# Three residual blocks with recurrent, attention, mLSTM and Fourier token mixing

A Trainium2 kernel in Tile, and a series of changes to it. Each change is traced through the code, then its result is given.

The kernel runs three residual blocks over 1024 tokens of width 1024, each a token mixer followed by a feed-forward part. The operands of `mm3` are split into a high and a low float32r part, and it adds three products of them in PSUM. In the third block `feats` projects gates and z, `states` builds the chunk states `C`, `weights` builds the intra-chunk weights, `heads` combines both directions into `H`, and `fourier` transforms z. Python generators interleave these pieces, with `FF`, `FW` and `FE` setting how many steps run after each unit of `heads`. PSUM tiles come from tag `a` (one bank) and tag `b` (two banks), large SBUF tiles from tag `x`, and Tile orders slot reuse and the accesses of different engines.

## The inputs

The reference program's inputs, by name, type and shape:

~~~text
x: float32 [1, 1024, 1024]
even_w_in: float32 [1, 1024, 2048]
even_b_in: float32 [1, 2048]
even_conv_w: float32 [1, 31, 512]
even_conv_b: float32 [1, 512]
even_cnorm_g: float32 [1, 512]
even_cnorm_b: float32 [1, 512]
even_lru_conv_w: float32 [1, 4, 512]
even_lru_conv_b: float32 [1, 512]
even_w_a: float32 [1, 8, 64, 64]
even_b_a: float32 [1, 512]
even_w_x: float32 [1, 8, 64, 64]
even_b_x: float32 [1, 512]
even_lru_lambda: float32 [1, 512]
even_w_out: float32 [1, 1024, 1024]
odd_w_qkv: float32 [1, 1024, 3072]
odd_lambda_q1: float32 [1, 64]
odd_lambda_k1: float32 [1, 64]
odd_lambda_q2: float32 [1, 64]
odd_lambda_k2: float32 [1, 64]
odd_subln_g: float32 [1, 128]
odd_w_out: float32 [1, 1024, 1024]
mix_ln_g: float32 [2, 1024]
mix_ln_b: float32 [2, 1024]
ffn_w_gate: float32 [2, 1024, 2816]
ffn_w_up: float32 [2, 1024, 2816]
ffn_w_down: float32 [2, 2816, 1024]
ffn_ln_g: float32 [2, 1024]
ffn_ln_b: float32 [2, 1024]
c_2: float32 [1, 1024]
w_ada_2: float32 [1, 1024, 6144]
b_ada_2: float32 [1, 6144]
w_in_2: float32 [1, 1024, 2064]
b_gate_2: float32 [1, 16]
mlstm_norm_w_2: float32 [1, 512]
w_out_2: float32 [1, 1024, 1024]
ln1_g_2: float32 [1, 1024]
ln1_b_2: float32 [1, 1024]
w_ff1_2: float32 [1, 1024, 4096]
b_ff1_2: float32 [1, 4096]
w_ff2_2: float32 [1, 4096, 1024]
b_ff2_2: float32 [1, 1024]
ln2_g_2: float32 [1, 1024]
ln2_b_2: float32 [1, 1024]
~~~

## The kernel

This version passes the check below. Parts that the changes do not touch are left out, as marked.

~~~python
import math
from contextlib import ExitStack
import numpy as np
import concourse.bass as bass
import concourse.tile as tile
from concourse import mybir
from concourse.masks import make_identity
F32 = mybir.dt.float32
F32R = mybir.dt.float32r
BF16 = mybir.dt.bfloat16
AF = mybir.ActivationFunctionType
ALU = mybir.AluOpType
AX = mybir.AxisListType
P = 128
S = 1024
D = 1024
KT = D // P
NTT = S // P
H512 = 512
EPS = 1e-5
DN_ALPHA = 4.0 ** 0.25
ALPHA2 = 2.0 ** 0.25
LAMBDA_INIT = 0.8 - 0.6 * math.exp(-0.3)
NF1 = 2816 // P
NF2 = 4096 // P
NEG = -1.0e30
LATE = 0
L2 = 2
DV = 1
LEAD = 2
FA, FB, FC = (4, 4, 3, 3, 3, 3, 2, 2), (4, 4, 4, 4, 1, 2, 2, 2), (2, 2, 2, 2, 1, 1, 1, 1)
ND2 = (2,) * 8
TS, TS0, TSM, T2 = True, False, True, 3
SE, SO, S2, S3, S4 = 1, 0, 1, 0, 1
NC1 = 0
EY = 2
W0 = 0
HA = 1
FF = (2, 2, 2, 2, 2, 2, 1, 1, 2, 1, 1, 2, 1, 1, 2, 1)
FW = (0, 0, 0, 0, 0, 0, 1, 1, 1, 1, 1, 1, 1, 1, 0, 0)
FE = (1, 1, 1, 1, 1, 1, 1, 1, 1, 1, 1, 1, 1, 1, 1, 1)
AF0, AS = 8, (0, 0, 0)
ME, MO = (0, 1, 2), (1, 0, 2)
NMV, N2 = 0, 1
LE, LO = 2, 2
LV, LF, TV, TF = 6, 4, 5, 3
COLS = {}
_n = 0
for _name, _w in (
    ("b_in", 16), ("conv_w", 124), ("conv_b", 4), ("cnorm_g", 4), ("cnorm_b", 4),
    ("lconv_w", 16), ("lconv_b", 4), ("b_a", 4), ("b_x", 4), ("lam", 4),
    ("subln_g", 1), ("b_ff1", 32), ("norm_w", 4), ("lqk", 4),
    ("c", 8), ("b_ada", 16), ("mix_g0", 8), ("mix_b0", 8), ("ffn_g0", 8), ("ffn_b0", 8), ("mix_g1", 8),
    ("mix_b1", 8),
):
    COLS[_name] = _n
    _n += _w
NCOL = _n
ROWS = ["mix_g0", "mix_b0", "ffn_g0", "ffn_b0", "mix_g1", "mix_b1", "ffn_g1", "ffn_b1",
        "ln1_g", "ln1_b", "ln2_g", "ln2_b", "b_ff2", "b_gate"] + [f"ada{m}" for m in range(6)]
def half(h):
    return slice(h * H512, (h + 1) * H512)
def blk(i):
    return slice(i * P, (i + 1) * P)
class Feat:
    def __init__(self, net):
        self.net, self.halves = net, [None, None]
    def __getitem__(self, h):
        if self.halves[h] is None:
            self.halves[h] = self.net.x16("xh"), self.net.x16("xl")
        return self.halves[h]
    def rows(self, k, i):
        hi, lo = self[i // 4]
        return hi[:, k, blk(i % 4)], lo[:, k, blk(i % 4)]
class Net:
    def __init__(self, ctx, tc, A):
# ... lines 77 to 79 left out
        pool = lambda name, bufs, **k: ctx.enter_context(tc.tile_pool(name=name, bufs=bufs, **k))
# ... lines 81 to 90 left out
        self.ident = self.cst.tile([P, P], F32, name="ident")
        make_identity(nc, self.ident)
        self.col = self.cst.tile([P, NCOL], F32, name="col")
        nc.sync.dma_start(self.col, A["cols"])
        self.ones = self.cst.tile([P, P], F32, name="ones")
        nc.gpsimd.memset(self.ones, 1.0)
        self.mhalf = self.cst.tile([P, 8], F32, name="mhalf")
        nc.gpsimd.memset(self.mhalf, -0.5)
    def name(self, s):
        self.n += 1
        return f"{s}_{self.n}"
    def c(self, name, i=0):
        k = COLS[name] + i
        return self.col[:, k:k + 1]
    def u(self, name, shape=(P, D), dt=F32):
        return self.up.tile(list(shape), dt, tag="u", name=self.name(name))
    def x16(self, name, shape=(P, KT, H512), dt=F32R):
        return self.xp.tile(list(shape), dt, tag="x", name=self.name(name))
    def small(self, name, w):
        return self.mp.tile([P, w], F32, tag=f"s{w}", name=self.name(name), bufs=16 if w <= 2 else (6 if w <= 8 else (2 if w > 16 else 1)))
    def tmp(self, name, bufs=3):
        return self.mp.tile([P, H512], F32, tag="t512", name=self.name(name), bufs=bufs)
    def pa(self, name):
        return self.psa.tile([P, H512], F32, tag="a", name=self.name(name))
    def pb(self, name):
        return self.psb.tile([P, D], F32, tag="b", name=self.name(name))
    def split(self, hi, lo, src):
        self.nc.scalar.copy(hi, src)
        self.nc.vector.tensor_sub(lo, src, hi.bitcast(F32))
    def raw(self, src, shape=(P, D)):
        r = self.rp.tile(list(shape), F32, tag="raw", name=self.name("raw"))
        self.nc.sync.dma_start(r, src)
        return r
    def wpair(self, r, shape=(P, D), pool=False):
        if pool:
            hi, lo = self.u("wh", shape, F32R), self.u("wl", shape, F32R)
        else:
            hi = self.wp.tile(list(shape), F32R, tag="w", name=self.name("wh"))
            lo = self.wp.tile(list(shape), F32R, tag="w", name=self.name("wl"))
        self.split(hi, lo, r)
        return hi, lo
    def weight(self, src, shape=(P, KT, P), pool=False):
        return self.wpair(self.raw(src, shape), shape, pool)
    def mm3(self, out, l, r, first, last):
        mm = self.nc.tensor.matmul
        mm(out, l[0], r[0], start=first, stop=False)
        mm(out, l[0], r[1], start=False, stop=False)
        mm(out, l[1], r[0], start=False, stop=last)
    def feat_steps(self, out, w, x, h):
        for k in range(KT):
            self.mm3(out, (w[0][:, k, :], w[1][:, k, :]),
                     (x[h][0][:, k, :], x[h][1][:, k, :]), k == 0, k == KT - 1)
            if k % 2:
                yield
    def feat(self, out, w, x, h):
        for _ in self.feat_steps(out, w, x, h):
            pass
    def gb(self, g, b):
        t = []
        for n in (g, b):
            r = ROWS.index(n)
            t.append(self.u("gb"))
            self.nc.sync.dma_start(t[-1], self.A["rows"][r:r + 1, :].to_broadcast([P, D]))
        return t
    def rsqrt(self, out, var, scale, eps):
        nc = self.nc
        nc.gpsimd.tensor_scalar(out, var, scale, eps, op0=ALU.mult, op1=ALU.add)
        nc.gpsimd.tensor_tensor(out, out, self.mhalf[:, :out.shape[-1]], op=ALU.pow)
    def stats(self, t, n):
        nc = self.nc
        parts = (n + H512 - 1) // H512
        st = self.mp.tile([P, parts, 6], F32, tag=f"bn{parts}", name=self.name("st"), bufs=6)
        for j in range(parts):
            nc.vector.bn_stats(st[:, j, :], t[:, j * H512:min(n, (j + 1) * H512)])
        mv = self.small("mv", 2)
        nc.vector.bn_aggr(mv, st)
        rs = self.small("rs", 1)
        self.rsqrt(rs, mv[:, 1:2], 1.0, EPS)
        return mv, rs
    def sum_of(self, t):
        a = self.sums[id(t)] = self.small("sum", 1)
        return a
    def ln_stats(self, t):
# ... lines 174 to 181 left out
        junk = self.mp.tile([P, D], BF16, tag="t512", name=self.name("junk"), bufs=3)
        nc.scalar.activation(junk, t, AF.Square, bias=nm, accum_out=sq)
        self.rsqrt(rs, sq, 1.0 / D, EPS)
        self.moments[id(t)] = nm, rs, -1.0
    def ln_apply(self, t, gb=None, eng=None, out=None, acc=False, on_dve=False):
        nc = self.nc
        o = t if out is None else out
        mu, rs, sign = self.moments.pop(id(t))
        if gb is not None and eng is None:
            nc.vector.scalar_tensor_tensor(o, t, mu, gb[0], op0=ALU.subtract if sign > 0 else ALU.add, op1=ALU.mult)
            nc.vector.scalar_tensor_tensor(o, o, rs, gb[1], op0=ALU.mult, op1=ALU.add,
                                           accum_out=self.sum_of(o) if acc else None)
        elif on_dve:
            nc.vector.tensor_scalar(o, t, mu, rs, op0=ALU.subtract if sign > 0 else ALU.add, op1=ALU.mult)
        else:
            nm = self.small("nm", 1)
            nc.gpsimd.tensor_scalar(nm, mu, -sign, rs, op0=ALU.mult, op1=ALU.mult)
            nc.scalar.activation(o, t, AF.Identity, bias=nm, scale=rs)
            if gb is not None:
                eng[0].tensor_mul(o, o, gb[0])
                eng[1].tensor_add(o, o, gb[1])
    def pipe(self, stages, tiles=range(NTT)):
        n = len(tiles)
        for t in range(n + max(lag for lag, _ in stages)):
            for lag, f in stages:
                if 0 <= t - lag < n:
                    f(tiles[t - lag])
    def to_feat(self, t, i, x, g=None, b=None, nd=4, small=False):
        nc = self.nc
        if small:
            ps = [self.pa("tr") for _ in range(2)]
            pk = [ps[k // 4][:, blk(k % 4)] for k in range(KT)]
        else:
            p = self.pb("tr")
            pk = [p[:, blk(k)] for k in range(KT)]
        for k in range(KT):
            nc.tensor.transpose(pk[k], t[:, blk(k)], self.ident)
        if g is not None:
            f = self.u("f", (P, KT, P))
            for k in range(KT):
# ... lines 222 to 224 left out
                else:
                    nc.scalar.activation(f[:, k, :], pk[k], AF.Identity, bias=b[:, k:k + 1],
                                         scale=g[:, k:k + 1])
        else:
# ... lines 229 to 231 left out
    def cols(self, name, n=KT):
        k = COLS[name]
        return self.col[:, k:k + n]
    def load_w_out(self, src, k0):
        w = self.x16("woh", (P, 4, D)), self.x16("wol", (P, 4, D))
        for k in range(4):
            r = self.raw(src[:, k0 + k, :])
            self.split(w[0][:, k, :], w[1][:, k, :], r)
        return w
    def y_tile(self):
        y = self.u("y", (P, 2, 4, P), F32R)
        return y[:, 0], y[:, 1]
    def rows_half(self, p, y, w, h, first=True):
        for k in range(4):
            self.mm3(p, (y[0][:, k, :], y[1][:, k, :]),
                     (w[0][:, k, half(h)], w[1][:, k, half(h)]), first and k == 0, k == 3)
    def rows_out(self, y, w):
        p = self.pb("yo")
        for h in range(2):
            self.rows_half(p[:, half(h)], y, w, h)
        return p
    def softplus_small(self, out, y, w, z):
# ... lines 254 to 263 left out
    def mixer_even(self, xr, xn, start):
# ... lines 265 to 286 left out
        ca = self.cst.tile([P, 8], F32, name="ca")
        nc.vector.tensor_scalar_mul(ca[:, 0:4], sp, 8.0)
        nc.vector.tensor_scalar_mul(ca[:, 4:8], sp, -8.0)
        def proj(t, evac):
            w = self.weight(A["w_in0"][t])
            for h in range(2):
                p = self.pa("pi")
                self.feat(p, w, x, h)
                evac(p, h)
# ... lines 296 to 302 left out
            def gate(p, h):
                nc.scalar.activation(g[:, half(h)], p, AF.Sigmoid, bias=self.c("b_in", 4 + c))
            def val(p, h):
                nc.vector.scalar_tensor_tensor(g[:, half(h)], p, self.c("b_in", c), g[:, half(h)],
                                               op0=ALU.add, op1=ALU.mult)
# ... lines 308 to 325 left out
        def r_proj(c):
            rec = recs[c] = self.u("rec")
            def evr(p, h):
                nc.scalar.activation(rec[:, half(h)], p, AF.Identity, bias=self.c("b_in", 12 + c))
            proj(12 + c, evr)
# ... lines 331 to 354 left out
            def evg(p, h):
                nc.scalar.activation(g[:, half(h)], p, AF.Gelu_apprx_tanh, bias=self.c("b_in", 8 + c))
# ... lines 357 to 377 left out
        def rows_b(p, i, last):
            for h in range(2):
                for c in range(4):
                    self.mm3(p[:, half(h)], (yb[c][0][:, blk(i)], yb[c][1][:, blk(i)]),
                             (wb[0][:, c, half(h)], wb[1][:, c, half(h)]), c == 0, last and c == 3)
        def prod_b(i):
            p = self.pb("yo")
            rows_b(p, i, True)
            nc.vector.scalar_tensor_tensor(xr[i], xr[i], DN_ALPHA, p, op0=ALU.mult, op1=ALU.add)
        ys, st = {}, {}
        norm, feat = self.mixer_end(xr, xn, "mix_g0", "mix_b0")
        def prep0(i):
            p = self.pa("pt")
            for c in range(4):
                nc.tensor.transpose(p[:, blk(c)], co[c][:, blk(i)], self.ident)
            mv, rs = self.stats(p, H512)
            t = st[i] = self.tmp("t")
            nc.vector.tensor_scalar(t, p, mv[:, 0:1], rs, op0=ALU.subtract, op1=ALU.mult)
# ... lines 396 to 405 left out
        def prod_ab(i):
            p, y = self.pb("yo"), ys.pop(i)
            rows_b(p, i, False)
            for h in range(2):
                self.rows_half(p[:, half(h)], y, wa, h, False)
            nc.vector.scalar_tensor_tensor(xr[i], xr[i], DN_ALPHA, p, op0=ALU.mult, op1=ALU.add,
                                           accum_out=self.sum_of(xr[i]) if SE else None)
        def prod_a(i):
            p = self.rows_out(ys.pop(i), wa)
            nc.vector.scalar_tensor_tensor(xr[i], xr[i], 1.0, p, op0=ALU.mult, op1=ALU.add,
                                           accum_out=self.sum_of(xr[i]) if SE else None)
# ... lines 417 to 425 left out
    def mixer_end(self, xr, xn, g, b):
        def norm(i):
            self.ln_stats(xr[i])
            self.ln_apply(xr[i])
        def feat(i):
            self.to_feat(xr[i], i, xn, self.cols(g), self.cols(b), small=TSM)
        return norm, feat
    def affine(self, xr, g, b):
        gb = self.gb(g, b)
        for t in xr:
            self.nc.vector.tensor_mul(t, t, gb[0])
            self.nc.vector.tensor_add(t, t, gb[1])
            yield
    def down_tile(self, i, hs, ws):
        p = self.pb("dn")
        for j, (hh, hl) in enumerate(hs):
            for h in range(2):
                self.mm3(p[:, half(h)], (hh[:, blk(i)], hl[:, blk(i)]),
                         (ws[j][0][:, half(h)], ws[j][1][:, half(h)]),
                         j == 0, j == len(hs) - 1)
        return p
    def until(self, gen):
        for r in gen:
            if r is not None:
                return r
# ... lines 451 to 457 left out
        def start():
            f = next(calls)
            begun.setdefault(f, front(f))
            next(begun[f])
            for _ in range(next(shares)):
                next(begin, None)
# ... lines 464 to 491 left out
        def down(i):
            if i == 4:
                for gen in rest:
                    self.until(gen)
            add(i, self.down_tile(i, *ready), True)
# ... lines 497 to 517 left out
        def add(i, p, last):
            nc.vector.scalar_tensor_tensor(xr[i], xr[i], 1.0 if done[i] else DN_ALPHA, p, op0=ALU.mult, op1=ALU.add,
                                           accum_out=self.sum_of(xr[i]) if last else None)
            done[i] = True
# ... lines 522 to 526 left out
        def norm(i):
            self.ln_stats(xr[i])
            self.ln_apply(xr[i])
        def feat(i):
            if i == 0:
                st["gb"] = self.gb(g, b)
            self.to_feat(xr[i], i, x, self.cols(g), self.cols(b), small=TS0)
            self.nc.vector.tensor_mul(xr[i], xr[i], st["gb"][0])
            self.nc.vector.tensor_add(xr[i], xr[i], st["gb"][1])
        return [(TV, lambda i: after(i, x)), (TF, feat), (1, norm)], x
    def odd_start(self):
        nc, A = self.nc, self.A
        self.spill = self.dram.tile([S, D], F32, name="spill")
# ... lines 540 to 550 left out
        self.nlam = self.cst.tile([P, 1], F32, name="nlam")
        nc.vector.tensor_sub(self.nlam, ex[:, 1:2], ex[:, 0:1])
        nc.vector.tensor_scalar_add(self.nlam, self.nlam, -LAMBDA_INIT)
    def v_weights(self, pair):
        return [self.weight(self.A["w_v"][pair, :, 4 * j:4 * j + 4, :], (P, 4, 2 * P)) for j in range(2)]
    def v_tile(self, x, w, v, i):
        p = self.pa("pv")
        for k in range(KT):
            self.mm3(p[:, :256], x.rows(k, i),
                     (w[k // 4][0][:, k % 4, :], w[k // 4][1][:, k % 4, :]), k == 0, k == KT - 1)
            if k % 4 == 3:
                yield
        self.nc.scalar.copy(v[i // 4][:, i % 4, :], p[:, :256])
    def odd_after(self, xr):
        st = {}
        def after(i, x):
            if i == 0:
                self.odd_start()
                st["w"] = self.v_weights(0)
                st["v"] = self.v0 = [self.u("v", (P, 4, 2 * P)) for _ in range(2)]
            self.nc.sync.dma_start(self.spill[blk(i), :], xr[i])
            for _ in self.v_tile(x, st["w"], st["v"], i):
                pass
        return after
    def mixer_odd(self, x, xr, xn, start):
        nc, A = self.nc, self.A
        spill, nlam = self.spill, self.nlam
        od = self.dram.tile([S, D], F32, name="od")
# ... lines 579 to 617 left out
        def vals(pair, part):
            if part == 0:
                vals.w = self.v_weights(pair)
                vt[pair] = [self.u("v", (P, 4, 2 * P)) for _ in range(2)]
            for i in range(4 * part, 4 * part + 4):
                yield from self.v_tile(x, vals.w, vt[pair], i)
# ... lines 624 to 711 left out
        def o_prod(i):
            p = self.rows_out(otile.pop(i), out["w"])
            nc.vector.scalar_tensor_tensor(xr[i], xr[i], 1.0, p, op0=ALU.mult, op1=ALU.add,
                                           accum_out=self.sum_of(xr[i]) if SO else None)
# ... lines 716 to 728 left out
                def filler(hd=hd):
                    if hd < 7:
                        yield from qk(hd + 1)
                    if hd < 6:
                        yield from vals(hd // 2 + 1, hd % 2)
                    else:
                        for _ in last:
                            yield
# ... lines 737 to 755 left out
    def ada(self):
        nc, A = self.nc, self.A
        self.mod = self.cst.tile([P, 16], F32, name="mod")
        self.modd = self.dram.tile([6, D], F32, name="modd")
        ca = self.cst.tile([P, KT], F32, name="cact")
        c0 = COLS["c"]
        nc.scalar.activation(ca, self.col[:, c0:c0 + KT], AF.Silu)
        for m in range(6):
# ... lines 764 to 780 left out
            else:
# ... lines 782 to 784 left out
                r = self.rp.tile([P, D], F32, tag="raw", name=self.name("raw"))
# ... lines 786 to 789 left out
    def mod_row(self, m):
        r = self.u("mrow")
        self.nc.sync.dma_start(r, self.modd[m:m + 1, :].to_broadcast([P, D]))
        return r
    def b2_tail(self, xr):
        nc, A = self.nc, self.A
        self.spill2 = self.dram.tile([S, D], F32, name="spill2")
        st, x = {}, Feat(self)
        def norm1(i):
            if i == 0:
                st["gb"] = self.gb("ffn_g1", "ffn_b1")
            self.ln_apply(xr[i], st["gb"], acc=True)
            nc.sync.dma_start(self.spill2[blk(i), :], xr[i])
        def norm2(i):
            self.ln_apply(xr[i], on_dve=N2)
        def feat(i):
            if i == 0:
                st["w"] = self.v2_weights(0)
                self.v1 = []
            self.to_feat(xr[i], i, x, self.mod[:, 8:16], self.mod[:, 0:8], ND2[i], TS)
        def vals(i):
            self.v2_tile(x, st["w"], i, 0)
        stats = lambda i: self.ln_stats(xr[i])
        return [(1, stats), (L2, stats), (LV, vals), (LF, feat), (1, norm1), (L2, norm2)], x
    def v2_weights(self, q):
        return [self.weight(self.A["w_v2"][q, :, 4 * j:4 * j + 4, :], (P, 4, 2 * P)) for j in range(2)]
    def v2_tile(self, x, w, i, q):
        p = self.pa("pv")
        for k in range(KT):
            self.mm3(p[:, :256], x.rows(k, i),
# ... lines 820 to 831 left out
    def block2_mix(self, x):
        nc, A = self.nc, self.A
        spill, v1 = self.spill2, self.v1
        ogd = self.dram.tile([4, P, S], F32, name="ogd")
        zd = self.dram.tile([4, P, S], F32, name="zd")
        yfd = self.dram.tile([4, P, S], F32, name="yfd")
        def vv(j, h):
            n = 4 * j + h
            return v1[n // 7][:, n % 7, :]
        gr = self.u("gr")
        w = self.weight(A["w_g2"], (P, KT, 40))
        for h in range(2):
            p = self.pa("pg")
            for k in range(KT):
                self.mm3(p[0:40, :], (w[0][:, k, :], w[1][:, k, :]),
                         (x[h][0][:, k, :], x[h][1][:, k, :]), k == 0, k == KT - 1)
            nc.scalar.copy(gr[0:40, half(h)], p[0:40, :])
        wv = self.v2_weights(1)
        self.v2_tile(x, wv, 0, 1)
# ... lines 851 to 853 left out
        def s64():
            k = next(n64)
            return gt_[:, k // 2, 64 * (k % 2):64 * (k % 2) + 64]
        g0 = self.small("g0", 16)
        r13 = ROWS.index("b_gate")
        nc.sync.dma_start(g0, A["rows"][r13:r13 + 1, 0:16].to_broadcast([P, 16]))
        pt = self.pa("pt")
        for i in range(NTT):
            nc.tensor.transpose(pt[:, 40 * i:40 * i + 40], gr[0:40, blk(i)], self.ident[0:40, 0:40])
        p3 = pt[:, 0:320].rearrange("p (t g) -> p t g", g=40)
        gi, gf, ex, y, lw, sp, gz = (s64() for _ in range(7))
        nc.vector.tensor_tensor(f3(gi), p3[:, :, 0:8], g0[:, 0:8].unsqueeze(1).to_broadcast([P, 8, 8]), op=ALU.add)
        nc.vector.tensor_tensor(f3(gf), p3[:, :, 32:40], g0[:, 8:16].unsqueeze(1).to_broadcast([P, 8, 8]), op=ALU.add)
        nc.vector.tensor_scalar_mul(y, gf, -1.0)
        nc.vector.tensor_tensor(y, y, gf, op=ALU.min)
# ... lines 869 to 877 left out
        RI, RF = self.u("RI"), self.u("RF")
        for src, dst in ((gf, RF), (gi, RI)):
# ... lines 880 to 883 left out
            nc.gpsimd.tensor_copy(f3(zb)[:, :, 4:8], f3(src)[:, :, 4:8])
            p = self.pb("pz")
            for c in range(8):
                nc.tensor.matmul(p[0:8, blk(c)], f3(zf)[:, c, :], self.ident, start=True, stop=False)
# ... lines 888 to 893 left out
        B, M = self.u("B"), self.u("M")
        ST = self.u("ST")
# ... lines 896 to 903 left out
        nc.gpsimd.tensor_copy(ch(mk)[:, 1:8, 0:1], ch(B)[:, 0:7, P - 1:P])
        nc.vector.tensor_tensor_scan(M[0:8, :], mk[0:8, :], ST[0:8, :], 0.0, op0=ALU.add, op1=ALU.max)
        mp = self.small("mprev", 8)
        nc.vector.memset(mp[0:8, 0:1], 0.0)
# ... lines 908 to 910 left out
        for t, src, sign in ((pw, RF, 1.0), (pm, M, -1.0)):
            nc.scalar.mul(t[0:8, :], src[0:8, :], sign)
            nc.vector.scalar_tensor_tensor(t[32:40, :], src[0:8, :], sign, t[0:8, :].bitcast(F32),
                                           op0=ALU.mult, op1=ALU.subtract)
# ... lines 915 to 923 left out
        TM = [self.u("TM", (P, 8, P)) for _ in range(2)]
        sm, sw = self.u("sm", (P, 8, P), F32R), self.u("sw", (P, 4, P), F32R)
        cm = self.u("cm")
        def proj_steps(t, evac):
            w = self.weight(A["w_in2"][t])
            for h in range(2):
                p = self.pa("pi")
                self.feat(p, w, x, h)
                evac(p, h)
                yield
        def proj(t, evac):
            for _ in proj_steps(t, evac):
                pass
        kq = [self.u("kq") for _ in range(4)]
        kT, qT = kq[:2], kq[2:]
        def kq_proj(t):
            proj(t, lambda p, h: nc.scalar.mul(kq[t][:, half(h)], p, 0.125 if t >= 2 else 1.0))
        self.v2_tile(x, wv, 7, 1)
        kq_proj(0)
# ... lines 943 to 953 left out
        mask = cm[:, 0:256].rearrange("p (d t) -> p d t", d=2)
        nc.sync.dma_start(mask, A["mask"])
        nc.sync.dma_start(cm[:, 256:512].rearrange("p (a b) -> p a b", a=2), A["dft_c"])
        CC, SS = cm[:, 256:384], cm[:, 384:512]
        z3 = cm[:, 512:1024].rearrange("p (g t) -> p g t", g=4)
        nc.gpsimd.memset(z3, 0.0)
        kq_proj(2)
        for src, t in ((ST, TM[0]), (STr, TM[1])):
            p = self.pb("ptm")
            for j in range(8):
                nc.tensor.transpose(p[:, blk(j)], src[:, blk(j)], self.ident)
            nc.scalar.copy(t, p.rearrange("p (j g) -> p j g", g=P))
        tm = lambda d, j, q, r: TM[d][:, j, 32 * q + r:32 * q + r + 1]
        kq_proj(3)
        pd = self.pa("pd")
        dcol = self.small("dcol", 32)
        for g in range(4):
            nc.tensor.matmul(pd[:, 8 * g:8 * g + 8], sw[0:8, g, :].bitcast(F32), dec[0:8, :], start=True, stop=True)
        nc.vector.tensor_copy(dcol, pd[:, 0:32])
        qs, ktok, C = [], [], []
        for pr in range(2):
            p = self.pb("pk")
            for j in range(8):
                nc.tensor.transpose(p[:, blk(j)], kT[pr][:, blk(j)], self.ident)
            t = self.u("ktok", (P, 8, P))
            nc.scalar.copy(t, p.rearrange("p (j g) -> p j g", g=P))
            ktok.append(t)
        for g in range(4):
            d, pr = g // 2, g % 2
            rows = slice(64 * d, 64 * d + 40)
            p = self.pb("pw")
            for h in range(2):
                nc.tensor.matmul(p[:, half(h)], sw[rows, g, :], pw[rows, half(h)], start=True, stop=True)
            t = self.u("qs")
            nc.vector.tensor_mul(t, p, qT[pr])
            qs.append(t)
        C = [self.u("C", (P, 7, P + 1)) for _ in range(4)]
        def states():
            for c in range(7):
                for g in range(4):
                    d, pr = g // 2, g % 2
                    cs = C[g]
                    j = 7 - c if d else c
                    p = self.pb("pc")[:, 0:H512]
                    kw = self.small("kw", P)
                    for e in range(2):
                        r = 2 * g + e
                        nc.vector.tensor_scalar(kw[:, 64 * e:64 * e + 64], ktok[pr][:, j, 64 * e:64 * e + 64],
                                                tm(d, j, 2, r), None, op0=ALU.mult)
                        nc.tensor.matmul(p[64 * e:64 * e + 64, 0:P + 1], kw[:, 64 * e:64 * e + 64],
                                         vv(j, 2 * pr + e), start=True, stop=True)
                    if c == 0:
                        nc.scalar.copy(cs[:, 0, :], p[:, 0:P + 1])
                    else:
                        nc.vector.scalar_tensor_tensor(cs[:, c, :], cs[:, c - 1, :],
                                                       dcol[:, 8 * g + c:8 * g + c + 1],
                                                       p[:, 0:P + 1], op0=ALU.mult, op1=ALU.add)
                    yield
        zs = self.small("zs", 8)
        def feats():
            for g in range(4):
                def evo(p, h):
                    t = self.tmp("og")
                    nc.scalar.activation(t, p, AF.Sigmoid)
                    nc.scalar.mul(t, t, self.c("norm_w", g))
                    nc.sync.dma_start(ogd[g, :, half(h)], t)
                yield from proj_steps(8 + g, evo)
            for gs in ((0,), (1,), (2, 3)):
                ws_ = [self.weight(A["w_in2"][4 + g]) for g in gs]
                for h in range(2):
                    for g, w in zip(gs, ws_):
                        p, z = self.pa("pi"), self.tmp("z")
                        self.feat(p, w, x, h)
                        nc.scalar.activation(z, p, AF.Identity, accum_out=zs[:, 2 * g + h:2 * g + h + 1])
                        nc.sync.dma_start(zd[g, :, half(h)], z)
                        yield (g, h) == (3, 0)
        H = {}
        def weights(pr, e, dst):
            es = slice(64 * e, 64 * e + 64)
            for d in range(2):
                r = 4 * d + 2 * pr + e
                rows = slice(64 * d, 64 * d + 40)
                t = dst[d]
                for h in range(2):
                    p = self.pa("pmb")
                    nc.tensor.matmul(p, sm[rows, r, :], pm[rows, half(h)], start=True, stop=True)
                    for j in range(4):
                        nc.vector.scalar_tensor_tensor(t[:, blk(4 * h + j)], p[:, blk(j)], tm(d, 4 * h + j, 0, r),
                                                       mask[:, d, :], op0=ALU.add, op1=ALU.add)
                nc.scalar.activation(t, t, AF.Exp)
                yield
            for h in range(2):
                p = self.pa("ps")
                for j in range(4):
                    b = blk(4 * h + j)
                    nc.tensor.matmul(p[:, blk(j)], kT[pr][es, b], qT[pr][es, b], start=True, stop=True)
                for d in range(2):
                    nc.vector.tensor_mul(dst[d][:, half(h)], dst[d][:, half(h)], p)
                yield
        def heads(pr, ws):
            hp = H[pr] = [self.u("H", (P, 4, 2 * P)) for _ in range(2)]
            for j in range(8):
                for e in range(2):
                    es = slice(64 * e, 64 * e + 64)
                    p3 = self.pa("pn").rearrange("p (d v) -> p d v", d=2)
                    for d in range(2):
                        g, c = 2 * d + pr, 7 - j if d else j
                        o = p3[:, d, 0:P + 1]
                        nc.tensor.matmul(o, ws[e][d][:, blk(j)], vv(j, 2 * pr + e), start=True, stop=(c == 0))
                        if c > 0:
                            nc.tensor.matmul(o, qs[g][es, blk(j)], C[g][es, c - 1, :], start=False, stop=True)
                    dn = self.small("dn", 2)
                    for d in range(2):
                        r = 32 + 4 * d + 2 * pr + e
                        nc.vector.scalar_tensor_tensor(dn[:, d:d + 1], p3[:, d, P:P + 1], -1.0,
                                                       TM[d][:, j, r:r + 1], op0=ALU.mult, op1=ALU.max)
                    nc.vector.tensor_max(dn, dn, p3[:, :, P])
                    nc.vector.reciprocal(dn, dn)
                    o = hp[j // 4][:, j % 4, e * P:(e + 1) * P]
                    if HA:
                        nc.scalar.mul(o, p3[:, 0, 0:P], dn[:, 0:1])
                    else:
                        nc.vector.tensor_scalar_mul(o, p3[:, 0, 0:P], dn[:, 0:1])
                    nc.vector.scalar_tensor_tensor(o, p3[:, 1, 0:P], dn[:, 1:2], o, op0=ALU.mult, op1=ALU.add)
                    yield
        def fold(gs):
            for g in gs:
                za, zb = self.tmp("za"), self.tmp("zb")
                nc.sync.dma_start(za, zd[g, :, 0:512])
                nc.sync.dma_start(zb, zd[g, :, 512:1024])
                t = zz[g]
                nc.vector.tensor_add(t[:, 0, 1:], za[:, 1:512], zb[:, 511:0:-1])
                nc.vector.tensor_sub(t[:, 1, 1:], za[:, 1:512], zb[:, 511:0:-1])
                nc.gpsimd.tensor_copy(t[:, 0, 0:1], za[:, 0:1])
                nc.gpsimd.memset(t[:, 1, 0:1], 0.0)
                nc.gpsimd.tensor_copy(z3[:, g, 0:1], zb[:, 0:1])
        def fourier():
            for q in range(4):
                for a, m in ((0, CC), (1, SS)):
                    p = self.pa("pu")
                    for g in range(4):
                        last = not (a == 1 and q == 0)
                        nc.tensor.matmul(p[:, blk(g)], zz[g][:, a, blk(q)], m, start=True, stop=last)
                        if not last:
                            nc.tensor.matmul(p[:, blk(g)], z3[:, g, :], CC, start=False, stop=True)
                    self.split(u4(q, 0)[:, a, :], u4(q, 1)[:, a, :], p)
                    yield
            acc2 = [self.pb("pf") for _ in range(2)]
            acc = [acc2[g // 2][:, half(g % 2)] for g in range(4)]
            for q in range(4):
                dt = self.weight(A["dft_t"][q], (P, 2, H512))
                for g in range(4):
                    for a in range(2):
                        self.mm3(acc[g], (u4(q, 0)[:, a, blk(g)], u4(q, 1)[:, a, blk(g)]),
                                 (dt[0][:, a, :], dt[1][:, a, :]), q == 0 and a == 0, q == 3 and a == 1)
                    yield
            zt = self.small("zt", 4)
            nc.vector.tensor_reduce(zt.unsqueeze(2), zs.rearrange("p (g h) -> p g h", h=2), axis=AX.X, op=ALU.add)
            p0 = self.pa("p0")
            for g in range(4):
                nc.tensor.matmul(p0[:, g:g + 1], CC, zt[:, g:g + 1], start=True, stop=True)
            for g in range(4):
                p, y = acc[g], self.tmp("y")
                nc.vector.tensor_copy(y[:, 0:1], p0[:, g:g + 1])
                nc.scalar.copy(y[:, 1:512], p[:, 0:511])
                nc.sync.dma_start(yfd[g, :, 0:512], y)
                y = self.tmp("y")
                nc.scalar.copy(y[:, 0:1], p[:, 511:512])
                nc.vector.tensor_copy(y[0:64, 1:], p[64:128, 510::-1])
                nc.vector.tensor_copy(y[64:128, 1:], p[0:64, 510::-1])
                nc.scalar.copy(y[0:1, 1:], p[0:1, 510::-1])
                nc.scalar.copy(y[64:65, 1:], p[64:65, 510::-1])
                nc.sync.dma_start(yfd[g, :, 512:1024], y)
                yield
        sg, ws = states(), None
        for free in feats():
            for _ in range(2):
                next(sg, None)
            if free:
                for _ in sg:
                    pass
                sc = self.x16("sc", (P, 4, D), F32)
                ws = [[sc[:, 2 * e + d, :] for d in range(2)] for e in range(2)]
                wg = (s_ for e in range(2) for s_ in weights(0, e, ws[e]))
                zq = self.x16("zq", (P, 4, D), F32)
                zz = [zq[:, g, :].rearrange("p (a t) -> p a t", a=2) for g in range(4)]
                for _ in range(W0):
                    next(wg, None)
                fold(range(2))
            elif ws:
                for _ in range(4):
                    next(wg, None)
        fold(range(2, 4))
        for _ in wg:
            pass
        uv = [self.x16("uv", (P, 4, D)) for _ in range(2)]
        u4 = lambda q, l: uv[l][:, q, :].rearrange("p (a c) -> p a c", a=2)
        fg = fourier()
        ws1 = [[zq[:, 2 * e + d, :] for d in range(2)] for e in range(2)]
        wg = (s_ for e in range(2) for s_ in weights(1, e, ws1[e]))
        for n, _ in enumerate(heads(0, ws)):
            for _ in range(FF[n]):
                next(fg, None)
            for _ in range(FW[n]):
                next(wg, None)
        for _ in wg:
            pass
        ys, w = {}, []
        def gather(i):
            oy = self.u("oy", (P, 2, 4, P))
            nc.sync.dma_start(oy[:, 0], ogd[:, :, blk(i)].rearrange("h p t -> p h t"))
            nc.sync.dma_start(oy[:, 1], yfd[:, :, blk(i)].rearrange("h p t -> p h t"))
            yf = self.y_tile()
            self.split(*yf, oy[:, 1])
            ys[i] = [yf, oy, None]
        def prod_f(i):
            p, y = self.pb("yo"), ys[i][0]
            ys[i][2] = p
            for h in range(2):
                for k in range(4):
                    self.mm3(p[:, half(h)], (y[0][:, k, :], y[1][:, k, :]),
                             (w[0][0][:, k, half(h)], w[0][1][:, k, half(h)]), k == 0, False)
                    if k % 2:
                        yield
        def early():
            for _ in fg:
                yield
            w.append(self.load_w_out(A["w_out2"], 4))
            for i in range(EY):
                gather(i)
            yield
            for i in range(EY):
                yield from prod_f(i)
        eg = early()
        for n, _ in enumerate(heads(1, ws1)):
            for _ in range(FE[n]):
                next(eg, None)
        for _ in eg:
            pass
# ... lines 1193 to 1197 left out
        def moments(i):
# ... lines 1199 to 1203 left out
            for h in range(4):
                st = self.mp.tile([P, 6], F32, tag="bn4", name=self.name("st"), bufs=4)
# ... lines 1206 to 1212 left out
            xr.append(self.u("xr"))
            nc.sync.dma_start(xr[i], spill[blk(i), :])
        def prep(i):
            oy, (nm, rs, hh) = ys[i][1], ys[i].pop()
            for h in range(4):
                nc.scalar.activation(hh[h], hh[h], AF.Identity, bias=nm[:, h:h + 1], scale=rs[:, h:h + 1])
            p = self.pa("pt")
            for h in range(4):
                nc.tensor.transpose(p[:, blk(h)], hh[h], self.ident)
            t, ym = self.tmp("t"), self.y_tile()
            t3 = t.rearrange("p (h t) -> p h t", h=4)
            nc.vector.tensor_mul(t3, p.rearrange("p (h t) -> p h t", h=4), oy[:, 0])
            self.split(*ym, t3)
            ys[i].append(ym)
        def prod(i):
# ... lines 1228 to 1231 left out
            for h in range(2):
                self.rows_half(p[:, half(h)], y, w[1], h, False)
            t = self.u("gm")
            nc.vector.tensor_mul(t, p, g1)
            nc.vector.scalar_tensor_tensor(xr[i], xr[i], ALPHA2, t, op0=ALU.mult, op1=ALU.add,
                                           accum_out=self.sum_of(xr[i]) if S2 else None)
        def norm1(i):
            self.ln_apply(xr[i], gb, acc=S3)
        def norm2(i):
            t = self.u("h2")
            self.ln_apply(xr[i], rows, (nc.gpsimd, nc.gpsimd), t)
            h2.append(t)
# ... lines 1244 to 1246 left out
    def block2_ff(self, xr, h2, out):
# ... lines 1248 to 1253 left out
        b2 = self.u("b2")
        nc.sync.dma_start(b2, A["rows"][r12:r12 + 1, :].to_broadcast([P, D]))
        nc.gpsimd.tensor_mul(b2, b2, g2)
        cnt = [0] * NTT
        st = {}
        def front(f):
            w1 = self.weight(A["w_f1"][f])
            hh, hl = self.u("hh", dt=F32R), self.u("hl", dt=F32R)
            for h in range(2):
                p = self.pa("pf")
                self.feat(p, w1, x, h)
                t = self.tmp("t")
                nc.scalar.activation(t, p, AF.Relu, bias=self.c("b_ff1", f))
                nc.vector.tensor_mul(t, t, t)
                self.split(hh[:, half(h)], hl[:, half(h)], t)
                yield hh, hl
        def down_weight(f):
            r = self.raw(A["w_f2"][f])
            nc.gpsimd.tensor_mul(r, r, g2)
            return self.wpair(r, pool=True)
        def add(i, p, last):
            nc.vector.scalar_tensor_tensor(xr[i], xr[i], 1.0 if cnt[i] else ALPHA2, p, op0=ALU.mult, op1=ALU.add,
                                           accum_out=self.sum_of(xr[i]) if last and S4 else None)
            if cnt[i] == 2:
                nc.gpsimd.tensor_add(xr[i], xr[i], b2)
            cnt[i] += 1
        def norm(i):
            if i == 0:
                st["gb"] = self.gb("ln2_g", "ln2_b")
            self.ln_apply(xr[i], st["gb"])
            nc.sync.dma_start(out[blk(i), :], xr[i])
        run = self.run_ffn(NF2, front, down_weight, add, [(1, lambda i: self.ln_stats(xr[i])), (1, norm)], 3)
        next(run)
        next(run)
def layout(inp):
    f = lambda a: np.ascontiguousarray(np.asarray(a, dtype=np.float32))
# ... lines 1290 to 1294 left out
    def tiles(w, n):
        k, m = w.shape
        return f(w.reshape(k // P, P, m // n, n).transpose(2, 1, 0, 3))
    def kmaj(w):
        return f(w.reshape(w.shape[0] // P, P, w.shape[1]).transpose(1, 0, 2))
    out["w_in0"] = tiles(g["even_w_in"][0], P)
    out["w_out0"] = kmaj(g["even_w_out"][0])
    wg = np.zeros((P, 8, P), np.float32)
    for j, n in enumerate(("even_w_a", "even_w_x")):
        for c in range(4):
            wg[0:64, 4 * j + c, 0:64] = g[n][0, 2 * c]
            wg[64:128, 4 * j + c, 64:128] = g[n][0, 2 * c + 1]
    out["w_gates"] = wg
    for l in range(2):
        a, b = tiles(g["ffn_w_gate"][l], P), tiles(g["ffn_w_up"][l], P)
# ... lines 1310 to 1321 left out
    def put(name, a):
        a = a.reshape(P, -1) if a.ndim == 2 else a.reshape(-1, P).T
        col[:, COLS[name]:COLS[name] + a.shape[1]] = a
# ... lines 1325 to 1335 left out
    put("b_ff1", g["b_ff1_2"][0])
    put("norm_w", g["mlstm_norm_w_2"][0])
    put("c", g["c_2"][0])
    put("b_ada", g["b_ada_2"][0][:2 * D])
# ... lines 1340 to 1359 left out
    w = g["w_in_2"][0]
    out["w_in2"] = tiles(np.concatenate([w[:, 256:512], w[:, 0:256], w[:, 1536:2048], w[:, 1024:1536]], axis=1), P)
    out["w_v2"] = tiles(w[:, 512:1024], 2 * P)
    wg = np.zeros((D, 40), np.float32)
    for j, (src, dst) in enumerate(((0, 0), (8, 4), (4, 32), (12, 36))):
        wg[:, dst:dst + 4] = w[:, 2048 + src:2048 + src + 4]
    out["w_g2"] = kmaj(wg)
    fr = np.concatenate([np.arange(64), [64], np.arange(127, 64, -1)])
    perm = np.concatenate([np.arange(512)] + [512 + P * q_ + fr for q_ in range(4)])
# ... lines 1369 to 1408 left out
def kernel(**inputs):
# ... lines 1410 to 1413 left out
    A = {}
    for n, a in arrays.items():
        A[n] = nc.dram_tensor(n, a.shape, mybir.dt.from_np(a.dtype), kind="ExternalInput").ap()
    out = nc.dram_tensor("y", (S, D), F32, kind="ExternalOutput").ap()
# ... lines 1418 to 1422 left out
~~~

## The check

Each version is built for the chip and then run in the instruction-level simulator with its race detector on. The run must end, and the outputs must be finite and agree with the reference within bounds. A version can fail by a data race (a PSUM bank conflict among them), a semaphore race, a deadlock, NaN or inf, wrong values, a read of memory that it has not written, or a refusal by the build. The simulator fills memory that was never written with NaN and refuses most reads of bytes that still belong to an earlier tile. Tile gives a tile its slot at its first write; tiles of one tag take their slots in the order in which the code first writes them, while other ready work may be reordered; a deadlock over slots is found when the kernel is built.

## Change 1, to the kernel above

~~~diff
--- before.py
+++ after.py
@@ -34,8 +34,6 @@
 SE, SO, S2, S3, S4 = 1, 0, 1, 0, 1
 NC1 = 0
 EY = 2
-W0 = 0
-HA = 1
 FF = (2, 2, 2, 2, 2, 2, 1, 1, 2, 1, 1, 2, 1, 1, 2, 1)
 FW = (0, 0, 0, 0, 0, 0, 1, 1, 1, 1, 1, 1, 1, 1, 0, 0)
 FE = (1, 1, 1, 1, 1, 1, 1, 1, 1, 1, 1, 1, 1, 1, 1, 1)
@@ -1012,20 +1010,20 @@
         zs = self.small("zs", 8)
         def feats():
             for g in range(4):
-                def evo(p, h):
-                    t = self.tmp("og")
-                    nc.scalar.activation(t, p, AF.Sigmoid)
-                    nc.scalar.mul(t, t, self.c("norm_w", g))
-                    nc.sync.dma_start(ogd[g, :, half(h)], t)
-                yield from proj_steps(8 + g, evo)
+                def evz(p, h):
+                    z = self.tmp("z")
+                    nc.scalar.activation(z, p, AF.Identity, accum_out=zs[:, 2 * g + h:2 * g + h + 1])
+                    nc.sync.dma_start(zd[g, :, half(h)], z)
+                yield from proj_steps(4 + g, evz)
             for gs in ((0,), (1,), (2, 3)):
-                ws_ = [self.weight(A["w_in2"][4 + g]) for g in gs]
+                ws_ = [self.weight(A["w_in2"][8 + g]) for g in gs]
                 for h in range(2):
                     for g, w in zip(gs, ws_):
-                        p, z = self.pa("pi"), self.tmp("z")
+                        p, t = self.pa("pi"), self.tmp("og")
                         self.feat(p, w, x, h)
-                        nc.scalar.activation(z, p, AF.Identity, accum_out=zs[:, 2 * g + h:2 * g + h + 1])
-                        nc.sync.dma_start(zd[g, :, half(h)], z)
+                        nc.scalar.activation(t, p, AF.Sigmoid)
+                        nc.scalar.mul(t, t, self.c("norm_w", g))
+                        nc.sync.dma_start(ogd[g, :, half(h)], t)
                         yield (g, h) == (3, 0)
         H = {}
         def weights(pr, e, dst):
@@ -1053,31 +1051,33 @@
         def heads(pr, ws):
             hp = H[pr] = [self.u("H", (P, 4, 2 * P)) for _ in range(2)]
             for j in range(8):
-                for e in range(2):
-                    es = slice(64 * e, 64 * e + 64)
-                    p3 = self.pa("pn").rearrange("p (d v) -> p d v", d=2)
-                    for d in range(2):
-                        g, c = 2 * d + pr, 7 - j if d else j
-                        o = p3[:, d, 0:P + 1]
+                for d in range(2):
+                    g = 2 * d + pr
+                    c = 7 - j if d else j
+                    p = self.pa("pn")
+                    p3 = p.rearrange("p (e v) -> p e v", v=256)
+                    for e in range(2):
+                        o = p3[:, e, 0:P + 1]
+                        es = slice(64 * e, 64 * e + 64)
                         nc.tensor.matmul(o, ws[e][d][:, blk(j)], vv(j, 2 * pr + e), start=True, stop=(c == 0))
                         if c > 0:
                             nc.tensor.matmul(o, qs[g][es, blk(j)], C[g][es, c - 1, :], start=False, stop=True)
                     dn = self.small("dn", 2)
-                    for d in range(2):
-                        r = 32 + 4 * d + 2 * pr + e
-                        nc.vector.scalar_tensor_tensor(dn[:, d:d + 1], p3[:, d, P:P + 1], -1.0,
-                                                       TM[d][:, j, r:r + 1], op0=ALU.mult, op1=ALU.max)
+                    r0 = 2 * g
+                    nc.vector.scalar_tensor_tensor(dn, p3[:, :, P], -1.0, TM[d][:, j, 32 + r0:32 + r0 + 2],
+                                                   op0=ALU.mult, op1=ALU.max)
                     nc.vector.tensor_max(dn, dn, p3[:, :, P])
                     nc.vector.reciprocal(dn, dn)
-                    o = hp[j // 4][:, j % 4, e * P:(e + 1) * P]
-                    if HA:
-                        nc.scalar.mul(o, p3[:, 0, 0:P], dn[:, 0:1])
-                    else:
-                        nc.vector.tensor_scalar_mul(o, p3[:, 0, 0:P], dn[:, 0:1])
-                    nc.vector.scalar_tensor_tensor(o, p3[:, 1, 0:P], dn[:, 1:2], o, op0=ALU.mult, op1=ALU.add)
+                    for e in range(2):
+                        o = hp[j // 4][:, j % 4, e * P:(e + 1) * P]
+                        if d == 0:
+                            nc.vector.tensor_scalar_mul(o, p3[:, e, 0:P], dn[:, e:e + 1])
+                        else:
+                            nc.vector.scalar_tensor_tensor(o, p3[:, e, 0:P], dn[:, e:e + 1], o,
+                                                           op0=ALU.mult, op1=ALU.add)
                     yield
-        def fold(gs):
-            for g in gs:
+        def fold():
+            for g in range(4):
                 za, zb = self.tmp("za"), self.tmp("zb")
                 nc.sync.dma_start(za, zd[g, :, 0:512])
                 nc.sync.dma_start(zb, zd[g, :, 512:1024])
@@ -1135,19 +1135,16 @@
                 sc = self.x16("sc", (P, 4, D), F32)
                 ws = [[sc[:, 2 * e + d, :] for d in range(2)] for e in range(2)]
                 wg = (s_ for e in range(2) for s_ in weights(0, e, ws[e]))
-                zq = self.x16("zq", (P, 4, D), F32)
-                zz = [zq[:, g, :].rearrange("p (a t) -> p a t", a=2) for g in range(4)]
-                for _ in range(W0):
-                    next(wg, None)
-                fold(range(2))
             elif ws:
                 for _ in range(4):
                     next(wg, None)
-        fold(range(2, 4))
         for _ in wg:
             pass
+        zq = self.x16("zq", (P, 4, D), F32)
         uv = [self.x16("uv", (P, 4, D)) for _ in range(2)]
         u4 = lambda q, l: uv[l][:, q, :].rearrange("p (a c) -> p a c", a=2)
+        zz = [zq[:, g, :].rearrange("p (a t) -> p a t", a=2) for g in range(4)]
+        fold()
         fg = fourier()
         ws1 = [[zq[:, 2 * e + d, :] for d in range(2)] for e in range(2)]
         wg = (s_ for e in range(2) for s_ in weights(1, e, ws1[e]))
~~~

The change projects z before the output gates in `feats`, makes `heads` iterate directions with both heads in one PSUM tile, and moves `zq` and one `fold` call after the gate loop. Two things are to be checked: whether each `H` slice receives both directions with its own `dn` column and `TM` entry, and whether `zq` gets its slot only after the last reader of the tile there.

In each pass `dn` column `e` is built from `p3[:, e, P]` and `TM` column `32 + r0 + e`, with `r0 = 2 * g = 4 * d + 2 * pr`. The pass with `d == 0` writes both 128-column halves of the `H` slice, and `d == 1` adds to both. `zq` is first written in `fold()`, behind `sc` and after the projection at (3, 0), the last reader of half 0 of `x`, whose two slots they can take. Both places hold.

The matmuls decide. One `pn` tile is 512 fp32 per partition, a single bank. At `j = 0`, `d = 1`, `c` is 7, so each `e` issues a 128-row matmul and then `qs[g][es, blk(j)]`, on partitions 0-63 for `e = 0` and 64-127 for `e = 1`. These two 64-row matmuls are different row tiles, and each writes 129 columns on all 128 partitions of that bank.

All four run on PE. The full-height matmul between the two is no semaphore wait. The Trainium skill's PSUM page forbids different row tiles in one bank at once and leaves the ordering to software. The pair is unordered, a data race.

Verdict: it fails with a data race.

Result: the version failed with a data race.

~~~text
PsumBankConflict: PSUM bank conflict (core 0): PE WRITE(pn_3186_19488) and the earlier PE WRITE(pn_3186_19488) both use PSUM bank 3, partitions 0-31, and nothing orders them: the earlier instruction is PE instruction #11972 and engine PE is only synchronized with PE instructions through #11965. PSUM collision: two Tensor Engine matmuls from different row tiles (stationary operands at SBUF partitions 0 and 64, tiling mode 64x128) write the same PSUM bank quadrant (partitions 0-127 and 0-127) without ordering. The PE array runs different row tiles of one tiling mode concurrently; on trn2 this is NRT error 1004 (PSUM_COLLISION) at 4 or more fp32 columns per matmul and silently wrong sums at 1-2 columns. Order the two with a semaphore wait, or put them on different banks. (neuron-cc's scheduler fences such pairs, in a pass concourse does not run; Tile serializes the accesses to each PSUM bank.)
[cut]
~~~

## Change 2, to the kernel above

~~~diff
--- before.py
+++ after.py
@@ -34,8 +34,6 @@
 SE, SO, S2, S3, S4 = 1, 0, 1, 0, 1
 NC1 = 0
 EY = 2
-W0 = 0
-HA = 1
 FF = (2, 2, 2, 2, 2, 2, 1, 1, 2, 1, 1, 2, 1, 1, 2, 1)
 FW = (0, 0, 0, 0, 0, 0, 1, 1, 1, 1, 1, 1, 1, 1, 0, 0)
 FE = (1, 1, 1, 1, 1, 1, 1, 1, 1, 1, 1, 1, 1, 1, 1, 1)
@@ -1012,20 +1010,20 @@
         zs = self.small("zs", 8)
         def feats():
             for g in range(4):
-                def evo(p, h):
-                    t = self.tmp("og")
-                    nc.scalar.activation(t, p, AF.Sigmoid)
-                    nc.scalar.mul(t, t, self.c("norm_w", g))
-                    nc.sync.dma_start(ogd[g, :, half(h)], t)
-                yield from proj_steps(8 + g, evo)
+                def evz(p, h):
+                    z = self.tmp("z")
+                    nc.scalar.activation(z, p, AF.Identity, accum_out=zs[:, 2 * g + h:2 * g + h + 1])
+                    nc.sync.dma_start(zd[g, :, half(h)], z)
+                yield from proj_steps(4 + g, evz)
             for gs in ((0,), (1,), (2, 3)):
-                ws_ = [self.weight(A["w_in2"][4 + g]) for g in gs]
+                ws_ = [self.weight(A["w_in2"][8 + g]) for g in gs]
                 for h in range(2):
                     for g, w in zip(gs, ws_):
-                        p, z = self.pa("pi"), self.tmp("z")
+                        p, t = self.pa("pi"), self.tmp("og")
                         self.feat(p, w, x, h)
-                        nc.scalar.activation(z, p, AF.Identity, accum_out=zs[:, 2 * g + h:2 * g + h + 1])
-                        nc.sync.dma_start(zd[g, :, half(h)], z)
+                        nc.scalar.activation(t, p, AF.Sigmoid)
+                        nc.scalar.mul(t, t, self.c("norm_w", g))
+                        nc.sync.dma_start(ogd[g, :, half(h)], t)
                         yield (g, h) == (3, 0)
         H = {}
         def weights(pr, e, dst):
@@ -1053,12 +1051,14 @@
         def heads(pr, ws):
             hp = H[pr] = [self.u("H", (P, 4, 2 * P)) for _ in range(2)]
             for j in range(8):
-                for e in range(2):
-                    es = slice(64 * e, 64 * e + 64)
-                    p3 = self.pa("pn").rearrange("p (d v) -> p d v", d=2)
-                    for d in range(2):
-                        g, c = 2 * d + pr, 7 - j if d else j
-                        o = p3[:, d, 0:P + 1]
+                for d in range(2):
+                    g = 2 * d + pr
+                    c = 7 - j if d else j
+                    p = self.pa("pn")
+                    p3 = p.rearrange("p (e v) -> p e v", v=256)
+                    for e in range(2):
+                        o = p3[:, e, 0:P + 1]
+                        es = slice(64 * e, 64 * e + 64)
                         nc.tensor.matmul(o, ws[e][d][:, blk(j)], vv(j, 2 * pr + e), start=True, stop=(c == 0))
                         if c > 0:
                             nc.tensor.matmul(o, qs[g][es, blk(j)], C[g][es, c - 1, :], start=False, stop=True)
@@ -1070,14 +1070,11 @@
                     nc.vector.tensor_max(dn, dn, p3[:, :, P])
                     nc.vector.reciprocal(dn, dn)
                     o = hp[j // 4][:, j % 4, e * P:(e + 1) * P]
-                    if HA:
-                        nc.scalar.mul(o, p3[:, 0, 0:P], dn[:, 0:1])
-                    else:
-                        nc.vector.tensor_scalar_mul(o, p3[:, 0, 0:P], dn[:, 0:1])
+                    nc.vector.tensor_scalar_mul(o, p3[:, 0, 0:P], dn[:, 0:1])
                     nc.vector.scalar_tensor_tensor(o, p3[:, 1, 0:P], dn[:, 1:2], o, op0=ALU.mult, op1=ALU.add)
                     yield
-        def fold(gs):
-            for g in gs:
+        def fold():
+            for g in range(4):
                 za, zb = self.tmp("za"), self.tmp("zb")
                 nc.sync.dma_start(za, zd[g, :, 0:512])
                 nc.sync.dma_start(zb, zd[g, :, 512:1024])
@@ -1135,19 +1132,16 @@
                 sc = self.x16("sc", (P, 4, D), F32)
                 ws = [[sc[:, 2 * e + d, :] for d in range(2)] for e in range(2)]
                 wg = (s_ for e in range(2) for s_ in weights(0, e, ws[e]))
-                zq = self.x16("zq", (P, 4, D), F32)
-                zz = [zq[:, g, :].rearrange("p (a t) -> p a t", a=2) for g in range(4)]
-                for _ in range(W0):
-                    next(wg, None)
-                fold(range(2))
             elif ws:
                 for _ in range(4):
                     next(wg, None)
-        fold(range(2, 4))
         for _ in wg:
             pass
+        zq = self.x16("zq", (P, 4, D), F32)
         uv = [self.x16("uv", (P, 4, D)) for _ in range(2)]
         u4 = lambda q, l: uv[l][:, q, :].rearrange("p (a c) -> p a c", a=2)
+        zz = [zq[:, g, :].rearrange("p (a t) -> p a t", a=2) for g in range(4)]
+        fold()
         fg = fourier()
         ws1 = [[zq[:, 2 * e + d, :] for d in range(2)] for e in range(2)]
         wg = (s_ for e in range(2) for s_ in weights(1, e, ws1[e]))
~~~

The change projects z before the output gates, delays `zq` and `fold`, does the combine multiply on VectorE, and regroups the matmuls in `heads` by direction. Two things are to be checked: whether `zq` gets its slot only after the last read of the tile it replaces, and whether the `dn` and `H` code indexes `p3` by the axis the matmuls filled and covers every `H` slice.

`zq` is first written in `fold()`, which now follows the gate loop. Half 0 of `x` is last read at (3, 0); `sc` and then `zq` can take its two slots, and `uv` the half-1 pair after (3, 1). This place holds.

In `heads` the inner `for e in range(2)` ends before `dn`, so `e` stays 1. The axis of `p3` is now the head, yet `dn` and the multiplies index it as direction. Worse, `o = hp[j // 4][:, j % 4, e * P:(e + 1) * P]` is columns 128 to 255 in all 16 passes, the second `d` pass overwriting the first. Columns 0 to 127 of every slice are never written. `moments` and `prep` loop `for h in range(4)`, two heads for each of two pairs, so the first head of pair 0 is read from unwritten `H` bytes.

A second fault is that `qs` rows 0-63 and 64-127 write one `pn` bank unordered. The unwritten read stops the run.

Verdict: it reads memory that it has not written, or goes out of bounds.

Result: the version read memory that it had not written, or went out of bounds.

~~~text
RuntimeError: Attempt to read data for sbuf tensor H_3180_19459 (id: 2216) accessed memory that's uninitialized
~~~

## Change 3, to the kernel above

~~~diff
--- before.py
+++ after.py
@@ -1098,8 +1098,7 @@
                             nc.tensor.matmul(p[:, blk(g)], z3[:, g, :], CC, start=False, stop=True)
                     self.split(u4(q, 0)[:, a, :], u4(q, 1)[:, a, :], p)
                     yield
-            acc2 = [self.pb("pf") for _ in range(2)]
-            acc = [acc2[g // 2][:, half(g % 2)] for g in range(4)]
+            acc = [self.pa("pf") for _ in range(4)]
             for q in range(4):
                 dt = self.weight(A["dft_t"][q], (P, 2, H512))
                 for g in range(4):
~~~

The change replaces the two `pb` tiles that hold the four accumulators of `fourier` with four `pa` tiles. Two things are to be checked: whether the `a` tag has enough slots for `p0` to be written while all four `acc` tiles await evacuation, and whether the `pn`, `pmb` and `ps` tiles interleaved from `heads` and `weights` can always obtain a slot in turn.

A `pa` tile is one PSUM bank and a `pb` tile two. The Trainium skill's PSUM page counts eight banks, and the removed lines kept two `pb` tiles live together, so tag `a` has at most four slots. `fourier` takes eight `pu` steps and then first writes the four `acc` tiles in steps 9 to 12. `FF` runs steps 9 and 10 after unit 4 of `heads`, 11 and 12 after unit 5. From there `acc` holds every `a` slot until its copies into `y`. The first write of the first `y` is `nc.vector.tensor_copy(y[:, 0:1], p0[:, g:g + 1])`, and `p0` is a fifth `a` tile. No slot exists for it.

The next `a` tile in the code is `pn` of unit 6 (`j = 3`, `e = 0`), ahead of `p0`. That `pn` waits for an `acc` slot. The `acc` slots wait for the copies into `y`. Those wait for `p0` to be written. `p0` stands behind `pn` in the tag's order and itself needs one of the four held slots. The circle is closed, and the build finds a deadlock.

Verdict: it deadlocks.

Result: the version deadlocked.

~~~text
DeadlockException: Deadlock detected!
Tile pn_3209_19625 (needed by I-19626, InstMatmult from kernel.py::1062) is waiting for a slot of tag 'a' of pool 'psa' (bufs=4); all of that tag's slots are held by pf_3200_19579, pf_3201_19580, pf_3202_19581, pf_3203_19582.
Tile woh_3306_20234 (needed by I-20238, InstTensorCopy from kernel.py::118) is waiting for a slot of tag 'x' of pool 'xp' (bufs=4); all of that tag's slots are held by sc_3152_19283, woh_3270_20012, wol_3271_20013, zq_3153_19284.
Tile raw_3311_20248 (needed by I-20249, InstDMACopy from kernel.py::122) is waiting for a slot of tag 'raw' of pool 'rp' (bufs=3); all of that tag's slots are held by raw_3308_20236, raw_3309_20240, raw_3310_20244.
If the tiles on a line above must be live at the same time, raise bufs= for their tag or give some of them another tag.
[cut]
~~~

## Change 4, to the kernel above

~~~diff
--- before.py
+++ after.py
@@ -34,8 +34,6 @@
 SE, SO, S2, S3, S4 = 1, 0, 1, 0, 1
 NC1 = 0
 EY = 2
-W0 = 0
-HA = 1
 FF = (2, 2, 2, 2, 2, 2, 1, 1, 2, 1, 1, 2, 1, 1, 2, 1)
 FW = (0, 0, 0, 0, 0, 0, 1, 1, 1, 1, 1, 1, 1, 1, 0, 0)
 FE = (1, 1, 1, 1, 1, 1, 1, 1, 1, 1, 1, 1, 1, 1, 1, 1)
@@ -1012,20 +1010,20 @@
         zs = self.small("zs", 8)
         def feats():
             for g in range(4):
-                def evo(p, h):
-                    t = self.tmp("og")
-                    nc.scalar.activation(t, p, AF.Sigmoid)
-                    nc.scalar.mul(t, t, self.c("norm_w", g))
-                    nc.sync.dma_start(ogd[g, :, half(h)], t)
-                yield from proj_steps(8 + g, evo)
+                def evz(p, h):
+                    z = self.tmp("z")
+                    nc.scalar.activation(z, p, AF.Identity, accum_out=zs[:, 2 * g + h:2 * g + h + 1])
+                    nc.sync.dma_start(zd[g, :, half(h)], z)
+                yield from proj_steps(4 + g, evz)
             for gs in ((0,), (1,), (2, 3)):
-                ws_ = [self.weight(A["w_in2"][4 + g]) for g in gs]
+                ws_ = [self.weight(A["w_in2"][8 + g]) for g in gs]
                 for h in range(2):
                     for g, w in zip(gs, ws_):
-                        p, z = self.pa("pi"), self.tmp("z")
+                        p, t = self.pa("pi"), self.tmp("og")
                         self.feat(p, w, x, h)
-                        nc.scalar.activation(z, p, AF.Identity, accum_out=zs[:, 2 * g + h:2 * g + h + 1])
-                        nc.sync.dma_start(zd[g, :, half(h)], z)
+                        nc.scalar.activation(t, p, AF.Sigmoid)
+                        nc.scalar.mul(t, t, self.c("norm_w", g))
+                        nc.sync.dma_start(ogd[g, :, half(h)], t)
                         yield (g, h) == (3, 0)
         H = {}
         def weights(pr, e, dst):
@@ -1070,14 +1068,11 @@
                     nc.vector.tensor_max(dn, dn, p3[:, :, P])
                     nc.vector.reciprocal(dn, dn)
                     o = hp[j // 4][:, j % 4, e * P:(e + 1) * P]
-                    if HA:
-                        nc.scalar.mul(o, p3[:, 0, 0:P], dn[:, 0:1])
-                    else:
-                        nc.vector.tensor_scalar_mul(o, p3[:, 0, 0:P], dn[:, 0:1])
+                    nc.vector.tensor_scalar_mul(o, p3[:, 0, 0:P], dn[:, 0:1])
                     nc.vector.scalar_tensor_tensor(o, p3[:, 1, 0:P], dn[:, 1:2], o, op0=ALU.mult, op1=ALU.add)
                     yield
-        def fold(gs):
-            for g in gs:
+        def fold():
+            for g in range(4):
                 za, zb = self.tmp("za"), self.tmp("zb")
                 nc.sync.dma_start(za, zd[g, :, 0:512])
                 nc.sync.dma_start(zb, zd[g, :, 512:1024])
@@ -1135,19 +1130,16 @@
                 sc = self.x16("sc", (P, 4, D), F32)
                 ws = [[sc[:, 2 * e + d, :] for d in range(2)] for e in range(2)]
                 wg = (s_ for e in range(2) for s_ in weights(0, e, ws[e]))
-                zq = self.x16("zq", (P, 4, D), F32)
-                zz = [zq[:, g, :].rearrange("p (a t) -> p a t", a=2) for g in range(4)]
-                for _ in range(W0):
-                    next(wg, None)
-                fold(range(2))
             elif ws:
                 for _ in range(4):
                     next(wg, None)
-        fold(range(2, 4))
         for _ in wg:
             pass
+        zq = self.x16("zq", (P, 4, D), F32)
         uv = [self.x16("uv", (P, 4, D)) for _ in range(2)]
         u4 = lambda q, l: uv[l][:, q, :].rearrange("p (a c) -> p a c", a=2)
+        zz = [zq[:, g, :].rearrange("p (a t) -> p a t", a=2) for g in range(4)]
+        fold()
         fg = fourier()
         ws1 = [[zq[:, 2 * e + d, :] for d in range(2)] for e in range(2)]
         wg = (s_ for e in range(2) for s_ in weights(1, e, ws1[e]))
~~~

The change projects z before the output gates in `feats`, always uses VectorE for the first multiply in `heads`, and allocates `zq` and calls `fold` once after the gate loop. Two things are to be checked: whether `sc`, `zq` and `uv` take `x` slots only after the last reads of the tiles there, and whether `zd` and `zs` are complete before `fold` and `fourier` read them.

`Feat` gives `x` two tiles per half, four of tag `x`; `sc`, `zq` and two `uv` tiles are four more. In the group `(2, 3)` half 0 is last read at (3, 0), the step that yields True, and half 1 at (3, 1). `sc` is first written by `weights(0, e, ws[e])` after (3, 0), `zq` by `fold()` after the loop, and `uv` by the first `split` of `fourier`. In that order, even with only four slots, `sc` and `zq` can take the half-0 slots and `uv` the half-1 slots. No projection stands behind the write that replaces its operand, so no release waits on the `x` tile that takes its slot.

`evz` runs for four `g` and two `h` before any gate weight is loaded. Eight stores fill `zd`, and eight `accum_out` columns `2 * g + h` fill all of `zs`. Tile indices `4 + g` for z and `8 + g` for the gates are unchanged. `zd` is a tracked DRAM tile, so each load in `fold` waits for its store's completion. `fourier` reads `zs` later still. In `heads`, VectorE writes every `o` before adding into it.

Verdict: it passes the check.

Result: the version passed the check.
